# A change to a kernel

A Trainium2 kernel in Tile. Each change is traced through the code before it is run; then its result is given, and at the end why.

## The inputs

From the reference program:

~~~python
D_MODEL = 2048
BATCH = 1
SEQ = 512
DEPTH = 1
DEC_BATCH = 8
DEC_SEQ = 16
PAST_LEN = 1024
CHUNK = 64
N_META = 16
D_MIX = D_MODEL
RWKV_DIM = D_MIX // 2
HEAD_DIM = 64
RWKV_HEADS = RWKV_DIM // HEAD_DIM
DECAY_LORA = 64
AAA_LORA = 64
GATE_LORA = 160
RWKV_COLS = 3 * RWKV_DIM + DECAY_LORA + AAA_LORA + GATE_LORA
CONV_CH = D_MIX - RWKV_DIM
CONV_W = 31
IN_COLS = RWKV_COLS + 2 * CONV_CH
D_FF = 5632
FFN_CONV_W = 3
RMS_EPS = 1e-6
LN_EPS = 1e-5
GN_EPS = 1e-5 * HEAD_DIM
kernel_name = "hymba_rwkv7_conformer_convffn_stream"
_first_inputs = setup_inputs
_narrow_inputs = setup_inputs
~~~

## The kernel

This version passes the check below. Parts that the changes do not touch are left out, as marked.

~~~python
import math
from contextlib import ExitStack
import concourse.bass as bass
import concourse.tile as tile
from concourse import mybir
from concourse._compat import with_exitstack
F32 = mybir.dt.float32
F32R = mybir.dt.float32r
AF = mybir.ActivationFunctionType
ALU = mybir.AluOpType
PSUM = bass.MemoryType.PSUM
DRAM = bass.MemoryType.DRAM
P = 128
D = 2048
KT = 16
# ... lines 16 to 18 left out
TOK = 656
H0, H1 = 384, 272
W0C, W1C = 384, 288
JT = 642
JS = 514
NPAIR = 8
NCT = 8
# ... lines 26 to 30 left out
C_ID, C_BO, C_CE, C_ON, C_MK, C_W = 0, 128, 256, 384, 512, 576
HP = 600
@with_exitstack
def hymba_stream_kernel(
    ctx: ExitStack, tc: tile.TileContext,
    x_prompt, x_sample, state_shift, state_wkv, cache_conv, cache_ffn_conv, meta,
    norm_mix, w_in, tshift_mu, w0, w_decay_up, a0, w_aaa_up, w_gate_up,
# ... lines 38 to 42 left out
    pairs=NPAIR, ctiles=NCT, ffts=NFF, dbg=None,
):
    nc = tc.nc
    act = nc.scalar.activation
    TT = nc.vector.tensor_tensor
    STT = nc.vector.scalar_tensor_tensor
    w_in2, w_out2, w_up2, w_dn2 = w_in[0], w_out[0], w_ffn_up[0], w_ffn_down[0]
    cst = ctx.enter_context(tc.tile_pool(name="cst", bufs=1))
    xtp = ctx.enter_context(tc.tile_pool(name="xtp", bufs=1))
    drp = ctx.enter_context(tc.tile_pool(name="drp", bufs=1, space=DRAM))
# ... lines 53 to 55 left out
    ident = consts[:, C_ID:C_ID + P]
    bones = consts[:, C_BO:C_BO + P]
    cent = consts[:, C_CE:C_CE + P]
    ones = consts[:, C_ON:C_ON + P]
    mask64 = consts[:, C_MK:C_MK + 64]
    eps = cst.tile([P, 4], F32, name="eps")
    nc.gpsimd.memset(eps[:, 0:1], 1e-6)
    nc.gpsimd.memset(eps[:, 1:2], 64 * 1e-5)
    nc.gpsimd.memset(eps[:, 2:3], 1e-5)
    nc.gpsimd.memset(eps[:, 3:4], 0.0)
    O_NM, O_NF, O_MU, O_W0, O_A0, O_KK, O_KA, O_RK, O_LG, O_LB = 0, 16, 32, 59, 67, 75, 83, 91, 99, 107
    parA = cst.tile([P, 115], F32, name="parA")
    O_CB, O_CG, O_CBB, O_FB, O_F0 = 0, 8, 16, 24, 68
    parB = cst.tile([P, 112], F32, name="parB")
# ... lines 70 to 76 left out
    xh, xl = [None] * KT, [None] * KT
    for k in range(KT):
        xh[k] = xtp.tile([P, TOK], F32R, tag=f"xh{k}", name=f"xh{k}")
        xl[k] = xtp.tile([P, TOK], F32R, tag=f"xl{k}", name=f"xl{k}")
    class Wp:
        pool = None
    def wprep(w2, k0, nk, c0, nc_, n4=4, gain=None):
        with tc.high_priority(offset=HP):
            st = Wp.pool.tile([P, 4, P], F32, tag="wst", name="wst")
            nc.sync.dma_start(
                st[:, :nk, :nc_],
# ... lines 88 to 90 left out
            act(hi[:, :nk, :nc_], st[:, :nk, :nc_], AF.Copy)
            lo = Wp.pool.tile([P, 4, P], F32R, tag="wlo", name="wlo")
            TT(lo[:, :nk, :nc_], st[:, :nk, :nc_], hi[:, :nk, :nc_].bitcast(F32), ALU.subtract)
        return hi, lo
    def gemm(w2, krows, c0, ncol, ah, al, splits, pool=None, tag="mm"):
        pool = pool or psA
        nk = len(ah)
        outs = [pool.tile([P, 512], F32, tag=tag, name="mm") for _ in splits]
        for u in range(0, nk, 4):
            hi, lo = wprep(w2, krows + u, 4, c0, ncol)
            for (s0, s1), ps in zip(splits, outs):
                o = ps[:ncol, :s1 - s0]
                for k in range(4):
                    kk = u + k
                    h, l = hi[:, k, :ncol], lo[:, k, :ncol]
                    nc.tensor.matmul(o, h, ah[kk][:, s0:s1], start=(kk == 0), stop=False)
                    nc.tensor.matmul(o, h, al[kk][:, s0:s1], start=False, stop=False)
                    nc.tensor.matmul(o, l, ah[kk][:, s0:s1], start=False, stop=(kk == nk - 1))
        return outs
    def split_hi_lo(dst_h, dst_l, src, scale=None):
        if scale is None:
            act(dst_h, src, AF.Copy)
            TT(dst_l, src, dst_h.bitcast(F32), ALU.subtract)
        else:
            act(dst_h, src, AF.Copy, scale=scale)
            STT(dst_l, src, scale, dst_h.bitcast(F32), ALU.mult, ALU.subtract)
    with ExitStack() as st_ctx:
        sp_ = st_ctx.enter_context(tc.tile_pool(name="startp", bufs=1))
# ... lines 119 to 122 left out
        ss = sp_.tile([P, 8], F32, name="ss")
        rs = sp_.tile([P, 8], F32, name="rs")
        for i, (src, n) in enumerate(srcs):
            xt = sp_.tile([P, D], F32, tag="xt", name="xt", bufs=4)
            nc.sync.dma_start(xt[:n], src)
            junk = sp_.tile([P, D], F32, tag="junk", name="junk", bufs=1)
            act(junk[:n], xt[:n], AF.Square, accum_out=ss[:n, i:i + 1])
            act(rs[:n, i:i + 1], ss[:n, i:i + 1], AF.Sqrt, bias=eps[:n, 0:1], scale=1.0 / D)
            nc.vector.reciprocal(rs[:n, i:i + 1], rs[:n, i:i + 1])
            nc.vector.tensor_scalar(xt[:n], xt[:n], rs[:n, i:i + 1], None, ALU.mult)
            toks.append((xt, n))
        def rows_to_cols(dst, pieces, name):
            tot = max(o + ap.shape[0] for ap, o in pieces)
            t = sp_.tile([P, P], F32, tag="prow", name=name, bufs=2)
# ... lines 137 to 140 left out
            ps = psS.tile([P, 512], F32, tag="ps", name="ps_par")
            nc.tensor.transpose(ps[:, :tot], t[:tot], ident[:tot, :tot])
            nc.scalar.activation(dst, ps[:, :tot], AF.Copy)
# ... lines 144 to 146 left out
        rows_to_cols(parA[:, :], [
# ... lines 148 to 150 left out
            (rv(w0[0], 8), O_W0), (rv(a0[0], 8), O_A0), (rv(k_k[0], 8), O_KK), (rv(k_a[0], 8), O_KA),
            (r_k[0].rearrange("(r h) c -> r (h c)", h=2), O_RK),
            (rv(lnx_g[0], 8), O_LG), (rv(lnx_b[0], 8), O_LB)], "prA")
        nc.vector.tensor_scalar(omm[:], parA[:, O_MU:O_MU + 27], -1.0, 1.0, ALU.mult, ALU.add)
        nc.vector.tensor_scalar(oka[:], parA[:, O_KA:O_KA + 8], -1.0, 1.0, ALU.mult, ALU.add)
        for q in range(2):
            t = sp_.tile([P, P], F32, tag="prow", name="prS", bufs=2)
# ... lines 158 to 160 left out
            ps = psS.tile([P, 512], F32, tag="ps", name="ps_par")
            nc.tensor.transpose(ps[:, :104], t[:104], ident[:104, :104])
            act(shiftT[:, 0:26, 4 * q:4 * q + 4], ps[:, :104].rearrange("p (b r) -> p r b", b=4), AF.Copy)
        t = sp_.tile([P, P], F32, tag="prow", name="prS", bufs=2)
        nc.sync.dma_start(t[0:NB, 0:32], state_shift[0, :, 0, 26 * P:RW])
        ps = psS.tile([P, 512], F32, tag="ps", name="ps_par")
        nc.tensor.transpose(ps[:32, :NB], t[:NB, :32], ident[:NB, :NB])
        act(shiftT[0:32, 26, :], ps[:32, :NB], AF.Copy)
        fcw = ffn_conv_w[0].rearrange("t (r c) -> (t r) c", c=P)
        rows_to_cols(parB[:, :], [
            (rv(conv_b[0], 8), O_CB), (rv(conv_ln_g[0], 8), O_CG), (rv(conv_ln_b[0], 8), O_CBB),
# ... lines 172 to 176 left out
        for c0, grp in ((0, (0, 1, 2, 3)), (400, (4, 5))):
            for k in range(KT):
                ps = psS.tile([P, 512], F32, tag="ps", name="ps_x")
                o = 0
                for i in grp:
                    xt, n = toks[i]
                    nc.tensor.transpose(ps[:, o:o + n], xt[:n, k * P:(k + 1) * P], ident[:n, :n])
                    o += n
                split_hi_lo(xh[k][:, c0:c0 + o], xl[k][:, c0:c0 + o], ps[:, :o], parA[:, O_NM + k:O_NM + k + 1])
    y_d = drp.tile([NPAIR, P, JT], F32, name="y_d")
    c_d = drp.tile([NCT, P, JT], F32, name="c_d")
    ncs_d = drp.tile([P, NCT * P], F32, name="ncs_d")
    nc.sync.dma_start(new_conv_s[0, :, 0:14, :], cache_conv[0, :, 16:30, :])
    mix = ExitStack()
    psB = mix.enter_context(tc.tile_pool(name="psB", bufs=2, space=PSUM))
    wp1 = mix.enter_context(tc.tile_pool(name="wp1", bufs=3))
    rw = mix.enter_context(tc.tile_pool(name="rw", bufs=1))
    Wp.pool = wp1
    sm = rw.tile([P, 416], F32, name="sm")
    nc.gpsimd.memset(sm[:], 1.0)
    nc.gpsimd.memset(sm[:, 0:128].rearrange("p (a b) -> p a b", b=16)[:, :, 0], 0.0)
    nc.gpsimd.memset(sm[:, 128:416].rearrange("p (a b) -> p a b", b=32)[:, :, 0], 0.0)
    la = rw.tile([P, 672], F32, name="la")
    ga = rw.tile([P, 672], F32, name="ga")
    gb = rw.tile([32, 672], F32, name="gb")
    isplits = [(0, H0), (H0, TOK)]
    xbk = [rw.tile([P, 16, 2, 32], F32, name="xbka"), rw.tile([P, 10, 2, 32], F32, name="xbkb")]
    xv = [rw.tile([P, 16, 2, 32], F32, name="xva"), rw.tile([P, 10, 2, 32], F32, name="xvb")]
    ar = [rw.tile([P, 16, 2, 32], F32, name="ara"), rw.tile([P, 10, 2, 32], F32, name="arb")]
    for t in xbk + xv + ar:
        nc.gpsimd.memset(t[:], 0.0)
    lp = rw.tile([116, 32, 32], F32, name="lp")
# ... lines 209 to 218 stand in the diff
        with tc.high_priority(offset=HP):
            pb0 = rw.tile([P, 24, 17], F32, tag="pb", name="pb0", bufs=3)
            pb1 = rw.tile([P, 18, 17], F32, tag="pb", name="pb1", bufs=3)
            r = slice(0, ncol)
            act(pb0[r, :, 1:17], pss[0][r, :H0].rearrange("p (a b) -> p a b", b=16), AF.Copy)
            act(pb1[r, 0:17, 1:17], pss[1][r, :H1].rearrange("p (a b) -> p a b", b=16), AF.Copy)
        nc.gpsimd.tensor_copy(pb0[r, 0:8, 0], shiftT[r, j, :])
        nc.gpsimd.memset(pb0[r, 8, 0:1], 0.0)
        nc.gpsimd.tensor_copy(pb0[r, 9:24, 0], pb0[r, 8:23, 16])
        nc.gpsimd.tensor_copy(pb1[r, 0, 0:1], pb0[r, 23, 16:17])
        nc.gpsimd.tensor_copy(pb1[r, 1:17, 0], pb1[r, 0:16, 16])
# ... lines 230 to 233 left out
        for hf, (pb, na) in enumerate(((pb0, 24), (pb1, 18))):
            s = wt()
            sv = s[r, :na * 16].rearrange("p (a b) -> p a b", b=16)
            act(sv, pb[r, :na, 1:17], AF.Copy, scale=omm[r, j:j + 1])
            STT(sv, pb[r, :na, 0:16], parA[r, O_MU + j:O_MU + j + 1], sv, ALU.mult, ALU.add)
            res.append(s)
        return res
    HW_ = ((0, W0C), (W0C, W1C))
    def lora():
        s = proj_shift(24, P)
        for hf, (o, n) in enumerate(HW_):
            act(la[0:64, o:o + n], s[hf][0:64, :n], AF.Tanh)
            nc.vector.tensor_copy(la[64:128, o:o + n], s[hf][64:128, :n])
        s = proj_shift(25, P)
        for hf, (o, n) in enumerate(HW_):
            act(ga[:, o:o + n], s[hf][:, :n], AF.Sigmoid)
        s = proj_shift(26, 32)
        for hf, (o, n) in enumerate(HW_):
            act(gb[:, o:o + n], s[hf][0:32, :n], AF.Sigmoid)
        for j0, j1, w in ((0, 26, P), (26, 27, 32)):
            for j in range(j0, j1):
                pass
    def put(hf, dst4, blk, fn):
        if hf == 0:
            fn(dst4[:, 0:8, blk, 0:16], lambda t: t[:, 0:128].rearrange("p (a b) -> p a b", b=16))
            fn(dst4[:, 8:16, blk, :], lambda t: t[:, 128:384].rearrange("p (a b) -> p a b", b=32))
        else:
# ... lines 261 to 291 stand in the diff
            if hf == 0:
                act(sig[:, :n], ps[:, :n], AF.Sigmoid, bias=par(O_W0))
# ... lines 294 to 306 stand in the diff
            pinv = wt()
            act(pinv[:, :n], cs[:, :n], AF.Exp, scale=CDEC)
            pf = cs
            act(pf[:, :n], cs[:, :n], AF.Exp, scale=-CDEC)
            if hf == 0:
                nc.gpsimd.tensor_copy(pc[:, 0:8], pf[:, 0:128].rearrange("p (a b) -> p a b", b=16)[:, :, 15])
# ... lines 313 to 331 stand in the diff
            ep[hf] = pf
        rs_ = proj_shift(i, P)
        bon = []
        for hf, (o, n) in enumerate(HW_):
            r, k = rs_[hf], ks[hf]
            put(hf, ar[hf], 1, lambda out, sl_: TT(out, sl_(r), sl_(ep[hf]), ALU.mult))
            bn = wt("bon", 2)
            TT(bn[:, :n], r[:, :n], k[:, :n], ALU.mult)
            bon.append(bn)
        vs = proj_shift(16 + i, P)
        for hf, (o, n) in enumerate(HW_):
            v = vs[hf]
            put(hf, xv[hf], 1, lambda out, sl_: act(out, sl_(v), AF.Copy))
# ... lines 345 to 358 stand in the diff
                    nc.tensor.matmul(
                        pv[64 * pr:64 * pr + 64, sp - g0, :],
                        slot(xbk, s)[64 * h:64 * h + 64, :, :],
                        slot(ar, s)[64 * h:64 * h + 64, :, :], start=True, stop=True, skip_group_check=True)
                for r0, r1, n_ in ((0, P, min(ng, 12 - g0)), (0, 64, 1 if g0 + ng == 13 else 0)):
                    if n_ == 0:
                        continue
                    a_ = 0 if r1 == P else 12 - g0
                    mk = mask64[:r1].unsqueeze(1).to_broadcast([r1, n_, 64])
                    TT(abt[:r1, g0 + a_:g0 + a_ + n_, h], pv[:r1, a_:a_ + n_], mk, ALU.mult)
        for pr in range(2):
            nc.sync.dma_start(ld[pr].rearrange("a h s t -> s (a h) t"),
                              abt[64 * pr:64 * pr + 32, :, :, 0:32].rearrange("s a h t -> s (a h) t"))
        for g in range(2):
            nc.sync.dma_start(lp[64 * g:64 * g + 52], ld[:].rearrange("r a h s t -> (r a h) s t"))
        tp = rw.tile([116, 16, 32], F32, tag="tp", name="tp", bufs=1)
# ... lines 375 to 377 left out
            nc.gpsimd.memset(tpf[64 * g:64 * g + 52, g:g + 34 * 15 + 1:34], 1.0)
        tmp = rw.tile([116, 144], F32, tag="ttmp", name="ttmp", bufs=1)
        for s in range(31):
            J, L = s // 2 + 1, 31 - s
            tv = tmp[:, :J * L].rearrange("p (j t) -> p j t", t=L)
            TT(tv, lp[:, s:s + 1, s + 1:32].to_broadcast([116, J, L]), tp[:, :J, s:s + 1].to_broadcast([116, J, L]), ALU.mult)
            TT(tp[:, :J, s + 1:32], tp[:, :J, s + 1:32], tv, ALU.add)
        for g in range(2):
            nc.sync.dma_start(td[:].rearrange("a (j g) t -> g a j t", g=2)[g], tp[64 * g:64 * g + 52])
        tt = rw.tile([P, 26, 32], F32, tag="tt", name="tt", bufs=1)
        for pr in range(2):
# ... lines 389 to 395 stand in the diff
                sp = 2 * q + z
                hf, o = (0, 2 * sp) if sp < 8 else (1, 2 * sp - 16)
                for w, t2 in enumerate((xbk[hf], xv[hf])):
                    nc.tensor.transpose(ps[:, (2 * z + w) * P:(2 * z + w + 1) * P],
# ... lines 400 to 411 stand in the diff
            z0 = 2 * (sp % 2)
            bk, uv = bu[:, z0], bu[:, z0 + 1]
            g = psB.tile([P, 2, 512], F32, tag="g", name="g", bufs=1)
            prs = (0, 1) if sp < 12 else (0,)
# ... lines 416 to 473 stand in the diff
        act(wo[:], pst[:].rearrange("p (a b) -> p a b", b=P), AF.Copy)
        for b2 in range(2):
# ... lines 476 to 482 stand in the diff
        nc.sync.dma_start(new_wkv_p[0, 0, 2 * i:2 * i + 2].rearrange("h v k -> v h k"),
# ... lines 484 to 503 stand in the diff
            TT(yc[:, :n], yc[:, :n], ps[:, :n], ALU.mult)
            if hf == 0:
                nc.sync.dma_start(y_d[i, :, JS:JT], yc[:, 0:128])
                nc.sync.dma_start(y_d[i, :, 0:242], yc[:, 142:384])
            else:
# ... lines 509 to 515 stand in the diff
        cbs = cbt[:, 558:558 + 368].rearrange("p (b t) -> p b t", t=46)
        nc.gpsimd.memset(cbp[:, 0:30], 0.0)
        ctok = rw.tile([120, 2, P], F32, tag="ctok", name="ctok", bufs=1)
        nc.sync.dma_start(ctok[:], cache_conv[0].rearrange("(q b) t c -> (b t) q c", q=2)[:, :, c * P:(c + 1) * P]
                          if False else cache_conv[0].rearrange("b t c -> (b t) c")[:, c * P:(c + 1) * P]
                          .rearrange("(q r) c -> r q c", q=2))
        ps = ms()
        for q in range(2):
# ... lines 524 to 530 stand in the diff
        pv = gemm(w_in2, 0, RW + c * P, P, xh, xl, isplits)
        with tc.high_priority(offset=HP):
            TT(cbs[:, :, 30:46], pv[0][:, 0:128].rearrange("p (b t) -> p b t", t=16),
               sg[0][:, 0:128].rearrange("p (b t) -> p b t", t=16), ALU.mult)
            TT(cbp[:, 30:286], pv[0][:, 128:384], sg[0][:, 128:384], ALU.mult)
# ... lines 536 to 542 stand in the diff
        act(nct[:30, 0], ps[:30, 0:P], AF.Copy)
        act(nct[:, 1], ps[:, P:2 * P], AF.Copy)
        nc.sync.dma_start(new_conv_p[0, 0, :, c * P:(c + 1) * P], nct[:30, 0])
        nc.sync.dma_start(ncs_d[:, c * P:(c + 1) * P], nct[:, 1])
        acc = cv("acc")
        ap_, as_ = acc[:, 0:JS], acc[:, JS:JT].rearrange("p (b t) -> p b t", t=16)
        for d in range(CWID):
            w_ = parD[:, d * 8 + c:d * 8 + c + 1]
            ip, is_ = cbp[:, 14 + d:14 + d + JS], cbs[:, :, d:d + 16]
            if d == 0:
                b_ = parB[:, O_CB + c:O_CB + c + 1]
                nc.vector.tensor_scalar(ap_, ip, w_, b_, ALU.mult, ALU.add)
                nc.vector.tensor_scalar(as_, is_, w_, b_, ALU.mult, ALU.add)
            else:
                STT(ap_, ip, w_, ap_, ALU.mult, ALU.add)
                STT(as_, is_, w_, as_, ALU.mult, ALU.add)
        nc.sync.dma_start(c_d[c], acc[:])
        if c == 0:
            csum[0] = cv("csum")
            nc.vector.tensor_copy(csum[0][:], acc[:])
# ... lines 563 to 606 stand in the diff
        nc.sync.dma_start(dbg["la"], la[:])
        nc.sync.dma_start(dbg["ga"], ga[:])
    for i in range(NPAIR):
        if i == NPAIR - 1:
# ... lines 611 to 617 stand in the diff
        nrow = rw.tile([9, RW], F32, tag="cvx", name="nrow", bufs=1) if False else None
        for j0 in range(0, 27, 4):
            js = range(j0, min(27, j0 + 4))
            ps = ms()
            wid = 0
            for j in js:
                m = P if j < 26 else 32
                nc.tensor.transpose(ps[:9, wid:wid + m], nsh[:m, j, :], ident[:m, :m])
                wid += m
            nr = rw.tile([9, 512], F32, tag="cb", name="nr", bufs=1)
            act(nr[:, :wid], ps[:9, :wid], AF.Copy)
            nc.sync.dma_start(new_shift_s[0, :, 0, j0 * P:j0 * P + wid], nr[0:8, :wid])
            nc.sync.dma_start(new_shift_p[0, 0, :, j0 * P:j0 * P + wid], nr[8:9, :wid])
    if ctiles < NCT or pairs < NPAIR:
        if dbg is not None and "y" in dbg:
            nc.sync.dma_start(dbg["y"][0:pairs], y_d[0:pairs])
        if dbg is not None and "c" in dbg:
            nc.sync.dma_start(dbg["c"][0:ctiles], c_d[0:ctiles])
        mix.close()
        return
    nc.sync.dma_start(new_conv_s[0, :, 14:30, :], ncs_d[:].rearrange("(b t) c -> b t c", t=16))
    ch, cl = conv_norm()
    accs = []
    xs_flat = x_sample.rearrange("b t d -> (b t) d")
    for m in range(KT):
        mc = slice(m * P, (m + 1) * P)
# ... lines 644 to 657 stand in the diff
        act(xs[:, 0:2], ps[:, P:P + 2], AF.Copy)
        po = gemm(w_out2, 8, m * P, P, ch, cl, jsplits)
        t = xtp.tile([P, JT], F32, tag=f"xh{m}" if m < 8 else f"xl{m - 8}", name=f"acc{m}")
        with tc.high_priority(offset=HP):
            for (a, b), pz in zip(jsplits, po):
                TT(t[:, a:b], pz[:, :b - a], xs[:, a:b], ALU.add)
        accs.append(t)
    mix.close()
    ymp = ctx.enter_context(tc.tile_pool(name="ymp", bufs=1))
    psC = ctx.enter_context(tc.tile_pool(name="psC", bufs=5, space=PSUM))
# ... lines 668 to 670 left out
    rstd2 = ff.tile([P, JT], F32, name="rstd2")
# ... lines 672 to 674 left out
    for i in range(NPAIR):
        yt_ = ub_("yld")
        nc.sync.dma_start(yt_[:, :JT], y_d[i])
        h = ymp.tile([P, JT], F32R, tag=f"yh{i}", name=f"yh{i}")
        l = ymp.tile([P, JT], F32R, tag=f"yl{i}", name=f"yl{i}")
        split_hi_lo(h[:], l[:], yt_[:, :JT])
        yh.append(h)
        yl.append(l)
    fa = lambda name: ff.tile([P, JT], F32, tag="fa", name=name, bufs=3)
    sqs = fa("sq2")
    nh, nl = [None] * KT, [None] * KT
    late = []
    def xnew_split(m):
        if m < 8:
            h = xtp.tile([P, JT], F32R, tag=f"xh{8 + m}", name=f"nh{m}")
            l = xtp.tile([P, JT], F32R, tag=f"xl{8 + m}", name=f"nl{m}")
        else:
            h = ymp.tile([P, JT], F32R, tag=f"yh{m - 8}", name=f"nh{m}")
            l = ymp.tile([P, JT], F32R, tag=f"yl{m - 8}", name=f"nl{m}")
        split_hi_lo(h[:], l[:], accs[m][:], parA[:, O_NF + m:O_NF + m + 1])
        nh[m], nl[m] = h, l
    for m in range(KT):
        po = gemm(w_out2, 0, m * P, P, yh, yl, jsplits)
        with tc.high_priority(offset=HP):
            for (a, b), pz in zip(jsplits, po):
                TT(accs[m][:, a:b], pz[:, :b - a], accs[m][:, a:b], ALU.add)
        if m == 0:
            act(sqs[:], accs[m][:], AF.Square)
        else:
            q = fa("sqm")
            act(q[:], accs[m][:], AF.Square)
            TT(sqs[:], sqs[:], q[:], ALU.add)
# ... lines 707 to 710 left out
    for a, b in jsplits:
        ps = psC.tile([P, 512], F32, tag="dn", name="ps_r2")
        nc.tensor.matmul(ps[:, :b - a], ones, sqs[:, a:b], start=True, stop=True)
        act(rstd2[:, a:b], ps[:, :b - a], AF.Sqrt, bias=eps[:, 0:1], scale=1.0 / D)
    nc.vector.reciprocal(rstd2[:], rstd2[:])
    zsplits = [(2, 322), (322, JT)]
    gts = {}
    nfo = [None]
    def up(j):
# ... lines 720 to 722 left out
        if b4 == 0:
# ... lines 724 to 728 left out
            for q in range(4):
                nc.tensor.transpose(ps[:, q * 16:(q + 1) * 16], fct[:, q * P:(q + 1) * P], ident[:16, :16])
            act(fcT[:], ps[:, :64].rearrange("p (a b) -> p a b", b=16), AF.Copy)
            gts["fc"] = fcT
        nc.gpsimd.tensor_copy(us_[:, :, 0:2], gts["fc"][:, b4].rearrange("p (b t) -> p b t", t=2))
        pu = gemm(w_up2, 0, j * P, P, nh, nl, jsplits)
        with tc.high_priority(offset=HP):
            TT(up_[:, 0:322], pu[0][:, :322], rstd2[:, 0:322], ALU.mult)
            TT(up_[:, 322:JS], pu[1][:, 0:192], rstd2[:, 322:JS], ALU.mult)
            TT(us_[:, :, 2:18], pu[1][:, 192:320].rearrange("p (b t) -> p b t", t=16),
               rstd2[:, JS:JT].rearrange("p (b t) -> p b t", t=16), ALU.mult)
# ... lines 740 to 742 left out
        ps = psC.tile([P, 512], F32, tag="dn", name="ps_nf")
        nc.tensor.transpose(ps[:18, :P], nl18[:], ident)
        act(nfo[0][:, b4], ps[:18, :P], AF.Copy)
        if b4 == 3:
            cc = slice((j - 3) * P, (j + 1) * P)
# ... lines 748 to 750 left out
        ap_, as_ = acc[:, 2:JS], acc[:, JS:JT].rearrange("p (b t) -> p b t", t=16)
        for d in range(3):
            w_ = parB[:, O_F0 + j:O_F0 + j + 1] if d == 0 else parC[:, (d - 1) * 44 + j:(d - 1) * 44 + j + 1]
            ip, is_ = up_[:, d:d + 512], us_[:, :, d:d + 16]
            if d == 0:
                b_ = parB[:, O_FB + j:O_FB + j + 1]
                nc.vector.tensor_scalar(ap_, ip, w_, b_, ALU.mult, ALU.add)
                nc.vector.tensor_scalar(as_, is_, w_, b_, ALU.mult, ALU.add)
            else:
                STT(ap_, ip, w_, ap_, ALU.mult, ALU.add)
                STT(as_, is_, w_, as_, ALU.mult, ALU.add)
        av = acc[:, 2:JT]
        act(av, av, AF.Gelu_apprx_tanh)
        TT(av, av, rstd2[:, 2:JT], ALU.mult)
        pz = gemm(w_up2, 0, DFF + j * P, P, nh, nl, zsplits)
        with tc.high_priority(offset=HP):
            for (a, b), p_ in zip(zsplits, pz):
                TT(acc[:, a:b], acc[:, a:b], p_[:, :b - a], ALU.mult)
        gh = ff.tile([P, 640], F32R, tag="gh", name="gh", bufs=5)
        gl = ff.tile([P, 640], F32R, tag="gl", name="gl", bufs=5)
        split_hi_lo(gh[:], gl[:], av)
        gts[j] = (gh, gl)
    fin = {}
    def down(blk, last):
# ... lines 775 to 777 left out
        for m in range(KT):
            pd = gemm(w_dn2, 4 * blk, m * P, P, ghs, gls, [(0, 320), (320, 640)], pool=psC, tag="dn")
            with tc.high_priority(offset=HP):
                for a, p_ in zip((2, 322), pd):
                    TT(accs[m][:, a:a + 320], p_[:, :320], accs[m][:, a:a + 320], ALU.add)
            if last:
                final(m)
    def spare(n, name):
        if n < 16:
            return xtp.tile([P, 512], F32, tag=(f"xh{8 + n}" if n < 8 else f"xl{n}"), name=name)
        n -= 16
        return ymp.tile([P, 512], F32, tag=(f"yh{n}" if n < 8 else f"yl{n - 8}"), name=name)
    def final(m):
        g4, q = divmod(m, 4)
        if m == 0:
            fin["ss"] = ff.tile([P, 5, 16], F32, tag="fss", name="fss", bufs=1)
            fin["fn"] = []
            for z in range(4):
                t = spare(20 + z, f"fnb{z}")
                nc.sync.dma_start(t[:], final_norm[z * 512:(z + 1) * 512].partition_broadcast(P))
                fin["fn"].append(t)
# ... lines 799 to 802 left out
        for grp in ((0, 1, 2, 3), (4,)):
            ps = psC.tile([P, 512], F32, tag="dn", name="ps_f")
            for n, i in enumerate(grp):
                a = 2 + 128 * i
                nc.tensor.transpose(ps[:, n * P:(n + 1) * P], accs[m][:, a:a + P], ident)
            for n, i in enumerate(grp):
                junk = ff.tile([P, P], F32, tag="junk2", name="junk2", bufs=2)
                act(junk[:], ps[:, n * P:(n + 1) * P], AF.Square, accum_out=fin["ss"][:, i, m:m + 1])
                TT(fin["y"][i, g4][:, q * P:(q + 1) * P], ps[:, n * P:(n + 1) * P],
# ... lines 812 to 819 left out
    nc.vector.tensor_reduce(rf[:], fin["ss"][:], mybir.AxisListType.X, ALU.add)
    act(rf[:], rf[:], AF.Sqrt, bias=eps[:, 0:1], scale=1.0 / D)
    nc.vector.reciprocal(rf[:], rf[:])
    ys_flat = y_sample.rearrange("b t d -> (b t) d")
    for i in range(5):
        for g4 in range(4):
# ... lines 826 to 828 left out
            else:
                act(t[:], t[:], AF.Copy, scale=rf[:, i:i + 1])
            cc = slice(g4 * 512, (g4 + 1) * 512)
            dst = y_prompt[0, i * P:(i + 1) * P, cc] if i < 4 else ys_flat[:, cc]
            nc.sync.dma_start(dst, t[:])
_INS = ["x_prompt", "x_sample", "state_shift", "state_wkv", "cache_conv", "cache_ffn_conv", "meta",
        "norm_mix", "w_in", "tshift_mu", "w0", "w_decay_up", "a0", "w_aaa_up", "w_gate_up",
# ... lines 836 to 839 left out
def _shape_consts():
# ... lines 841 to 843 left out
    blk = np.kron(np.eye(2), np.ones((64, 64)))
# ... lines 845 to 852 left out
def kernel(**inputs):
# ... lines 854 to 861 left out
    for name, a in feeds:
        arrays[f"in_{name}_dram"] = a
        args.append(nc.dram_tensor(f"in_{name}_dram", a.shape, _mybir.dt.from_np(a.dtype), kind="ExternalInput").ap())
    for i, shape in enumerate(_OUTS):
        args.append(nc.dram_tensor(f"out_{i}_dram", shape, _mybir.dt.float32, kind="ExternalOutput").ap())
# ... lines 867 to 870 left out
~~~

## The check

Each version is built for the chip and then run in the instruction-level simulator with its race detector on. The run must end, and the outputs must be finite and agree with the reference within bounds. A version can fail by a data race, a semaphore race, a deadlock, NaN or inf, wrong values, a read of memory that it has not written, or a refusal by the build. The simulator fills memory that was never written with NaN and refuses most reads of bytes that still belong to an earlier tile. Tile gives a tile its slot at its first write; tiles of one tag take their slots in the order in which the code first writes them, while other ready work may be reordered; a deadlock over slots is found when the kernel is built. The race detector takes semaphore waits and drains, with what follows from them, as order. Queue order serves between TensorE's matmuls and transposes, except in the row-tile case below; on another engine it does not order a compute instruction's write after an earlier compute instruction's read, whatever the distance. It also counts as data races, when nothing orders them, two engines on one PSUM bank and 32-partition quadrant, reads included; two matmuls from different row tiles of one tiling mode into one bank and quadrant; and two Pool instructions in which different Q7 cores both read or both write the same 16 partitions, the cores being counted from each operand's start partition. A wait on an engine's compute instruction covers its earlier compute instructions. Most reads of SBUF or PSUM bytes last written under another tensor's name are refused, padding included.

## Change 1, to the kernel above

~~~diff
--- before.py
+++ after.py
@@ -209,10 +209,12 @@
     nc.gpsimd.memset(lp[:], 0.0)
     abt = rw.tile([P, 13, 2, 64], F32, name="abt")
     nc.gpsimd.memset(abt[64:128, 12], 0.0)
-    def wt(tag="w", bufs=9):
+    def wt(tag="w", bufs=8):
         return rw.tile([P, 384], F32, tag=tag, name=tag, bufs=bufs)
     def ms():
-        return psB.tile([P, 512], F32, tag="ms", name="ms", bufs=2)
+        return psB.tile([P, 512], F32, tag="ma", name="ma", bufs=1)
+    def mb():
+        return psB.tile([P, 512], F32, tag="mb", name="mb", bufs=2)
     def proj_shift(j, ncol):
         c0 = j * P
         pss = gemm(w_in2, 0, c0, ncol, xh, xl, isplits)
@@ -261,31 +263,27 @@
             fn(dst4[:, 0:9, blk, :], lambda t: t[:, 0:288].rearrange("p (a b) -> p a b", b=32))
     def pair(i):
         cs_ = slice(i * P, (i + 1) * P)
-        wda = rw.tile([P, P], F32, tag="wda", name="wda", bufs=2)
+        wda = rw.tile([P, P], F32, tag="wda", name="wda", bufs=1)
         nc.sync.dma_start(wda[0:64], w_decay_up[0, :, cs_])
         nc.sync.dma_start(wda[64:128], w_aaa_up[0, :, cs_])
-        wga = rw.tile([P, P], F32, tag="wga", name="wga", bufs=1)
-        wgb = rw.tile([32, P], F32, tag="wgb", name="wgb", bufs=1)
-        nc.sync.dma_start(wga[:], w_gate_up[0, 0:128, cs_])
-        nc.sync.dma_start(wgb[:], w_gate_up[0, 128:160, cs_])
         rkb = rw.tile([P, P], F32, tag="rkb", name="rkb", bufs=1)
         nc.vector.tensor_scalar(rkb[:], bones, parA[:, O_RK + i:O_RK + i + 1], None, ALU.mult)
         par = lambda o: parA[:, o + i:o + i + 1]
-        sl = rw.tile([P, 4, P], F32, tag="st", name="sl", bufs=2)
-        for b2 in range(2):
-            for h in range(2):
-                nc.sync.dma_start(sl[64 * b2:64 * b2 + 64, :, 64 * h:64 * h + 64],
-                                  state_wkv[0].rearrange("(q b) h v k -> b h v q k", b=2)[b2, 2 * i + h])
-        s0 = rw.tile([P, 8, 64], F32, tag="st", name="s0", bufs=2)
-        pst = ms()
-        for q in range(4):
-            nc.tensor.transpose(pst[:, q * P:(q + 1) * P], sl[:, q, :], ident)
-        act(s0[:], pst[:].rearrange("p (a b) -> p a b", b=64), AF.Copy)
-        pc = rw.tile([P, 26], F32, tag="pc", name="pc", bufs=1)
+        pc = rw.tile([P, 26], F32, tag="pc", name="pc", bufs=2)
         ks = proj_shift(8 + i, P)
         ep = [None, None]
         for hf, (o, n) in enumerate(HW_):
             k = ks[hf]
+            kk = wt()
+            act(kk[:, :n], k[:, :n], AF.Copy, scale=par(O_KK))
+            sq = wt()
+            act(sq[:, :n], k[:, :n], AF.Square, scale=par(O_KK))
+            ps = ms()
+            nc.tensor.matmul(ps[:, :n], bones, sq[:, :n], start=True, stop=True)
+            act(sq[:, :n], ps[:, :n], AF.Sqrt)
+            nc.vector.tensor_scalar(sq[:, :n], sq[:, :n], 1e-12, None, ALU.max)
+            nc.vector.reciprocal(sq[:, :n], sq[:, :n])
+            TT(kk[:, :n], kk[:, :n], sq[:, :n], ALU.mult)
             ps = ms()
             nc.tensor.matmul(ps[:, :n], wda[0:64], la[0:64, o:o + n], start=True, stop=True)
             sig = wt()
@@ -294,13 +292,13 @@
             else:
                 act(sig[:, :H1], ps[:, :H1], AF.Sigmoid, bias=par(O_W0))
                 nc.gpsimd.memset(sig[:, H1:n], 0.0)
-            cs = wt()
-            nc.vector.tensor_tensor_scan(cs[:, :n], sm[:, 0:n] if hf == 0 else sm[:, 128:128 + n], sig[:, :n],
-                                         0.0, ALU.mult, ALU.add)
             ps = ms()
             nc.tensor.matmul(ps[:, :n], wda[64:128], la[64:128, o:o + n], start=True, stop=True)
             a = wt()
             act(a[:, :n], ps[:, :n], AF.Sigmoid, bias=par(O_A0))
+            cs = wt()
+            nc.vector.tensor_tensor_scan(cs[:, :n], sm[:, 0:n] if hf == 0 else sm[:, 128:128 + n], sig[:, :n],
+                                         0.0, ALU.mult, ALU.add)
             TT(sig[:, :n], cs[:, :n], sig[:, :n], ALU.subtract)
             pp = sig
             act(pp[:, :n], sig[:, :n], AF.Exp, scale=-CDEC)
@@ -313,19 +311,9 @@
                 nc.gpsimd.tensor_copy(pc[:, 8:16], pf[:, 128:384].rearrange("p (a b) -> p a b", b=32)[:, :, 31])
             else:
                 nc.gpsimd.tensor_copy(pc[:, 16:25], pf[:, 0:288].rearrange("p (a b) -> p a b", b=32)[:, :, 31])
-            kk = wt()
-            act(kk[:, :n], k[:, :n], AF.Copy, scale=par(O_KK))
-            sq = wt()
-            act(sq[:, :n], k[:, :n], AF.Square, scale=par(O_KK))
-            ps = ms()
-            nc.tensor.matmul(ps[:, :n], bones, sq[:, :n], start=True, stop=True)
-            act(sq[:, :n], ps[:, :n], AF.Sqrt)
-            nc.vector.tensor_scalar(sq[:, :n], sq[:, :n], 1e-12, None, ALU.max)
-            nc.vector.reciprocal(sq[:, :n], sq[:, :n])
-            TT(kk[:, :n], kk[:, :n], sq[:, :n], ALU.mult)
-            TT(sq[:, :n], kk[:, :n], a[:, :n], ALU.mult)
-            put(hf, xbk[hf], 0, lambda out, sl_: TT(out, sl_(sq), sl_(pinv), ALU.mult))
             put(hf, ar[hf], 0, lambda out, sl_: STT(out, sl_(kk), -1.0, sl_(pp), ALU.mult, ALU.mult))
+            TT(kk[:, :n], kk[:, :n], a[:, :n], ALU.mult)
+            put(hf, xbk[hf], 0, lambda out, sl_: TT(out, sl_(kk), sl_(pinv), ALU.mult))
             act(a[:, :n], a[:, :n], AF.Identity, bias=oka[:, i:i + 1], scale=par(O_KA))
             TT(k[:, :n], k[:, :n], a[:, :n], ALU.mult)
             put(hf, xbk[hf], 1, lambda out, sl_: TT(out, sl_(k), sl_(pinv), ALU.mult))
@@ -345,14 +333,32 @@
             ps = ms()
             nc.tensor.matmul(ps[:, :n], rkb[:], bon[hf][:, :n], start=True, stop=True)
             TT(bon[hf][:, :n], ps[:, :n], v[:, :n], ALU.mult)
+        return pc, bon
+    def slot(t2, s):
+        return t2[0][:, s] if s < 16 else t2[1][:, s - 16]
+    def core(i, pc, bon):
+        cs_ = slice(i * P, (i + 1) * P)
+        par = lambda o: parA[:, o + i:o + i + 1]
+        wga = rw.tile([P, P], F32, tag="wga", name="wga", bufs=1)
+        wgb = rw.tile([32, P], F32, tag="wgb", name="wgb", bufs=1)
+        nc.sync.dma_start(wga[:], w_gate_up[0, 0:128, cs_])
+        nc.sync.dma_start(wgb[:], w_gate_up[0, 128:160, cs_])
+        sl = rw.tile([P, 4, P], F32, tag="st", name="sl", bufs=2)
+        for b2 in range(2):
+            for h in range(2):
+                nc.sync.dma_start(sl[64 * b2:64 * b2 + 64, :, 64 * h:64 * h + 64],
+                                  state_wkv[0].rearrange("(q b) h v k -> b h v q k", b=2)[b2, 2 * i + h])
+        s0 = rw.tile([P, 8, 64], F32, tag="st", name="s0", bufs=2)
+        pst = mb()
+        for q in range(4):
+            nc.tensor.transpose(pst[:, q * P:(q + 1) * P], sl[:, q, :], ident)
+        act(s0[:], pst[:].rearrange("p (a b) -> p a b", b=64), AF.Copy)
         ld = drp.tile([2, 13, 2, 32, 32], F32, tag="ld", name="ld", bufs=2)
         td = drp.tile([52, 32, 32], F32, tag="td", name="td", bufs=2)
-        def slot(t2, s):
-            return t2[0][:, s] if s < 16 else t2[1][:, s - 16]
         for g0 in range(0, 13, 8):
             ng = min(8, 13 - g0)
             for h in range(2):
-                ps = ms()
+                ps = mb()
                 pv = ps[:].rearrange("p (a c) -> p a c", c=64)
                 for s in range(2 * g0, min(25, 2 * (g0 + ng))):
                     sp, pr = divmod(s, 2)
@@ -389,7 +395,7 @@
             nc.sync.dma_start(tt[64 * pr:64 * pr + 32], td[26 * pr:26 * pr + 26].rearrange("a c t -> c a t"))
         bus = {}
         def make_bu(q):
-            ps = ms()
+            ps = mb()
             bu = rw.tile([P, 4, P], F32, tag="bu", name="bu", bufs=3)
             m = min(2, 13 - 2 * q)
             for z in range(m):
@@ -400,12 +406,62 @@
                                         t2[:, o:o + 2].rearrange("p a b c -> p (a b c)"), ident)
             act(bu[:, :2 * m], ps[:, :2 * m * P].rearrange("p (a c) -> p a c", c=P), AF.Copy)
             bus[q] = bu
+        def wv(tag, name, bufs):
+            return rw.tile([P, 384], F32, tag=tag, name=name, bufs=bufs)
+        yf = [wv("yf", "yf0", 2), wv("yf", "yf1", 2)]
+        v2 = lambda t: t.rearrange("p (h c) -> p h c", h=2)
+        hs = [slice(0, 64), slice(64, 128)]
+        mm = lambda o_, l_, r_, st_, sp_: nc.tensor.matmul(o_, l_, r_, start=st_, stop=sp_, skip_group_check=True)
+        make_bu(0)
+        make_bu(1)
+        g = psB.tile([P, 2, 512], F32, tag="g", name="g", bufs=1)
+        for s in range(8):
+            sp, pr = divmod(s, 2)
+            o = 64 * pr
+            for h in range(2):
+                mm(g[o:o + 64, h, sp * 64:sp * 64 + 64], slot(ar, s)[hs[h], :, :], s0[hs[h], s, :], sp == 0, False)
+            for h in range(2):
+                mm(g[o:o + 32, h, sp * 64:sp * 64 + 64], abt[o + 32:o + 64, sp, h, 0:32],
+                   bus[sp // 2][o + 32:o + 64, 2 * (sp % 2) + 1, hs[h]], False, False)
+        zs8 = rw.tile([P, 2, 256], F32, tag="z8", name="zs8", bufs=1)
+        for pr in range(2):
+            o = 64 * pr
+            act(zs8[o:o + 32], g[o:o + 32, :, 0:256], AF.Copy)
+        for s in range(8):
+            sp, pr = divmod(s, 2)
+            o = 64 * pr
+            for h in range(2):
+                mm(g[o:o + 32, h, 256 + sp * 64:320 + sp * 64], tt[o:o + 32, 2 * sp + h, :],
+                   zs8[o:o + 32, h, sp * 64:sp * 64 + 64], sp == 0, True)
+        for pr in range(2):
+            o = 64 * pr
+            for q in range(2):
+                act(bus[q][o:o + 32].rearrange("p (z w) (h c) -> p z w h c", w=2, h=2)[:, :, 1],
+                    g[o:o + 32, :, 256 + q * 128:384 + q * 128].rearrange("p h (z c) -> p z h c", z=2), AF.Copy)
+        ps = mb()
+        for s in range(8):
+            sp, pr = divmod(s, 2)
+            o = 64 * pr
+            bu = bus[sp // 2]
+            z0 = 2 * (sp % 2)
+            for h in range(2):
+                mm(ps[hs[h], s * 64:s * 64 + 64], bu[o:o + 64, z0, hs[h]], bu[o:o + 64, z0 + 1, hs[h]], True, True)
+            for h in range(2):
+                mm(g[o + 32:o + 64, h, sp * 64:sp * 64 + 64], abt[o:o + 64, sp, h, 32:64],
+                   bu[o:o + 64, z0 + 1, hs[h]], False, True)
+        TT(s0[:], ps[:].rearrange("p (b c) -> p b c", c=64), s0[:], ALU.add)
+        TT(s0[:], s0[:], pc[:, 0:8].unsqueeze(2).to_broadcast([P, 8, 64]), ALU.mult)
+        yt8 = rw.tile([P, 4, 2, 64], F32, tag="z8", name="yt8", bufs=1)
+        act(yt8[:], g[:, :, 0:256].rearrange("p h (z c) -> p z h c", z=4), AF.Copy)
+        psy = mb()
+        for sp in range(4):
+            nc.tensor.transpose(psy[:, sp * P:(sp + 1) * P], yt8[:, sp].rearrange("p h c -> p (h c)"), ident)
+        act(yf[0][:, 0:128].rearrange("p (a b) -> p a b", b=16),
+            psy[:].rearrange("p (s c) -> p s c", c=64)[:, :, 32:48], AF.Copy)
         S = rw.tile([P, 64], F32, tag="S", name="S", bufs=3)
         nc.gpsimd.memset(S[:], 0.0)
-        yf = [wt(), wt()]
-        make_bu(0)
-        psy = None
-        for sp in range(13):
+        make_bu(2)
+        for sp in range(4, 13):
             if sp % 2 == 0 and sp + 2 < 13:
                 make_bu(sp // 2 + 1)
             bu = bus[sp // 2]
@@ -416,58 +472,38 @@
             for pr in prs:
                 s = 2 * sp + pr
                 o = 64 * pr
-                Sin = s0[:, s, :] if s < 8 else S[:]
+                spc = rw.tile([P, 64], F32, tag="spc", name="spc", bufs=2)
+                nc.gpsimd.tensor_scalar(spc[:], S[:], pc[:, s:s + 1], None, ALU.mult)
                 zs = rw.tile([P, P], F32, tag="zs", name="zs", bufs=2)
                 for h in range(2):
-                    hh = slice(64 * h, 64 * h + 64)
-                    nc.tensor.matmul(g[o:o + 64, h, 0:64], slot(ar, s)[hh, :, :], Sin[hh], start=True, stop=False,
-                                     skip_group_check=True)
+                    mm(g[o:o + 64, h, 0:64], slot(ar, s)[hs[h], :, :], S[hs[h]], True, False)
                 for h in range(2):
-                    hh = slice(64 * h, 64 * h + 64)
-                    nc.tensor.matmul(g[o:o + 32, h, 0:64], abt[o + 32:o + 64, sp, h, 0:32], uv[o + 32:o + 64, hh],
-                                     start=False, stop=False, skip_group_check=True)
-                v2 = lambda t: t.rearrange("p (h c) -> p h c", h=2)
-                nc.vector.tensor_copy(v2(zs[o:o + 32]), g[o:o + 32, :, 0:64])
+                    mm(g[o:o + 32, h, 0:64], abt[o + 32:o + 64, sp, h, 0:32], uv[o + 32:o + 64, hs[h]], False, False)
+                act(v2(zs[o:o + 32]), g[o:o + 32, :, 0:64], AF.Copy)
                 for h in range(2):
-                    hh = slice(64 * h, 64 * h + 64)
-                    nc.tensor.matmul(g[o:o + 32, h, 64:128], tt[o:o + 32, 2 * sp + h, :],
-                                     zs[o:o + 32, hh], start=True, stop=True, skip_group_check=True)
+                    mm(g[o:o + 32, h, 64:128], tt[o:o + 32, 2 * sp + h, :], zs[o:o + 32, hs[h]], True, True)
                 nc.vector.tensor_copy(v2(uv[o:o + 32]), g[o:o + 32, :, 64:128])
-                ps = psB.tile([P, 512], F32, tag="s", name="s", bufs=1)
                 for h in range(2):
-                    hh = slice(64 * h, 64 * h + 64)
-                    nc.tensor.matmul(ps[hh, 0:64], bk[o:o + 64, hh], uv[o:o + 64, hh], start=True, stop=True,
-                                     skip_group_check=True)
-                if s < 8:
-                    TT(s0[:, s, :], ps[:, 0:64], s0[:, s, :], ALU.add)
-                    nc.vector.tensor_scalar(s0[:, s, :], s0[:, s, :], pc[:, s:s + 1], None, ALU.mult)
-                else:
-                    spc = rw.tile([P, 64], F32, tag="spc", name="spc", bufs=2)
-                    nc.vector.tensor_scalar(spc[:], S[:], pc[:, s:s + 1], None, ALU.mult)
-                    S2 = rw.tile([P, 64], F32, tag="S", name="S", bufs=3)
-                    STT(S2[:], ps[:, 0:64], pc[:, s:s + 1], spc[:], ALU.mult, ALU.add)
-                    S = S2
+                    mm(g[o + 32:o + 64, h, 0:64], abt[o:o + 64, sp, h, 32:64], uv[o:o + 64, hs[h]], False, True)
                 for h in range(2):
-                    hh = slice(64 * h, 64 * h + 64)
-                    nc.tensor.matmul(g[o + 32:o + 64, h, 0:64], abt[o:o + 64, sp, h, 32:64], uv[o:o + 64, hh],
-                                     start=False, stop=True, skip_group_check=True)
+                    mm(g[hs[h], 0, 128:192], bk[o:o + 64, hs[h]], uv[o:o + 64, hs[h]], True, True)
+                S2 = rw.tile([P, 64], F32, tag="S", name="S", bufs=3)
+                STT(S2[:], g[:, 0, 128:192], pc[:, s:s + 1], spc[:], ALU.mult, ALU.add)
+                S = S2
             yt = rw.tile([P, P], F32, tag="yt", name="yt", bufs=2)
             rows = P if sp < 12 else 64
-            act(yt[:rows].rearrange("p (h c) -> p h c", h=2), g[:rows, :, 0:64], AF.Copy)
-            if sp in (0, 4, 8, 12):
-                psy = ms()
+            act(v2(yt[:rows]), g[:rows, :, 0:64], AF.Copy)
+            if sp % 4 == 0:
+                psy = mb()
             q = sp % 4
             nc.tensor.transpose(psy[:, q * P:q * P + rows], yt[:rows], ident[:rows, :rows])
-            if sp == 3:
-                v_ = psy[:].rearrange("p (s c) -> p s c", c=64)[:, :, 32:48]
-                act(yf[0][:, 0:128].rearrange("p (a b) -> p a b", b=16), v_, AF.Copy)
-            elif sp in (7, 11):
+            if sp in (7, 11):
                 v_ = psy[:].rearrange("p (s c) -> p s c", c=64)[:, :, 32:64]
                 d_ = yf[0][:, 128:384] if sp == 7 else yf[1][:, 0:256]
                 act(d_.rearrange("p (a b) -> p a b", b=32), v_, AF.Copy)
             elif sp == 12:
                 act(yf[1][:, 256:272], psy[:, 32:48], AF.Copy)
-        pst = ms()
+        pst = mb()
         for q in range(4):
             nc.tensor.transpose(pst[:, q * P:(q + 1) * P], s0[:, 2 * q:2 * q + 2, :].rearrange("p a b -> p (a b)"), ident)
         wo = rw.tile([P, 4, P], F32, tag="st", name="wo", bufs=2)
@@ -476,7 +512,7 @@
             for h in range(2):
                 nc.sync.dma_start(new_wkv_s[0].rearrange("(q b) h v k -> b h v q k", b=2)[b2, 2 * i + h],
                                   wo[64 * b2:64 * b2 + 64, :, 64 * h:64 * h + 64])
-        pst = ms()
+        pst = mb()
         nc.tensor.transpose(pst[:64, :P], S[:], ident)
         wo2 = rw.tile([64, P], F32, tag="st", name="wo2", bufs=2)
         act(wo2[:], pst[:64, :P], AF.Copy)
@@ -484,20 +520,20 @@
                           wo2[:].rearrange("v (h k) -> v h k", k=64))
         for hf, n in ((0, H0), (1, H1)):
             y = yf[hf]
-            ps = ms()
+            ps = mb()
             nc.tensor.matmul(ps[:, :n], cent, y[:, :n], start=True, stop=True)
-            sq = wt()
+            sq = wv("gn", "gn", 1)
             act(sq[:, :n], ps[:, :n], AF.Square)
             yc = y
             act(yc[:, :n], ps[:, :n], AF.Copy)
-            ps = ms()
+            ps = mb()
             nc.tensor.matmul(ps[:, :n], bones, sq[:, :n], start=True, stop=True)
             act(sq[:, :n], ps[:, :n], AF.Sqrt, bias=eps[:, 1:2], scale=1.0 / 64)
             nc.vector.reciprocal(sq[:, :n], sq[:, :n])
             TT(yc[:, :n], yc[:, :n], sq[:, :n], ALU.mult)
             act(yc[:, :n], yc[:, :n], AF.Identity, bias=par(O_LB), scale=par(O_LG))
             TT(yc[:, :n], yc[:, :n], bon[hf][:, :n], ALU.add)
-            ps = ms()
+            ps = mb()
             o = HW_[hf][0]
             nc.tensor.matmul(ps[:, :n], wga[:], ga[:, o:o + n], start=True, stop=False)
             nc.tensor.matmul(ps[:, :n], wgb[:], gb[:, o:o + n], start=False, stop=True)
@@ -509,7 +545,7 @@
                 nc.sync.dma_start(y_d[i, :, 242:JS], yc[:, 0:272])
     csum = [None]
     def cv(name):
-        return rw.tile([P, JT], F32, tag="cv", name=name, bufs=4)
+        return rw.tile([P, JT], F32, tag="cv", name=name, bufs=2)
     def conv(c):
         cbt = rw.tile([P, 558 + 8 * 46], F32, tag="cb", name="cbt", bufs=1)
         cbp = cbt[:, 0:558]
@@ -524,7 +560,7 @@
             nc.tensor.transpose(ps[:, q * 120:(q + 1) * 120], ctok[:, q, :], ident[:120, :120])
         act(cbs[:, :, 0:30], ps[:, 0:240].rearrange("p (b t) -> p b t", t=30), AF.Copy)
         pg = gemm(w_in2, 0, RW + 1024 + c * P, P, xh, xl, isplits)
-        sg = [wt(), wt()]
+        sg = [wt("sg", 2), wt("sg", 2)]
         with tc.high_priority(offset=HP):
             act(sg[0][:, :H0], pg[0][:, :H0], AF.Sigmoid)
             act(sg[1][:, :H1], pg[1][:, :H1], AF.Sigmoid)
@@ -536,7 +572,7 @@
             TT(cbp[:, 286:558], pv[1][:, :H1], sg[1][:, :H1], ALU.mult)
         ps = ms()
         nc.tensor.transpose(ps[:30, 0:P], cbp[:, 528:558], ident)
-        cn = wt()
+        cn = wt("sg", 2)
         nc.gpsimd.tensor_copy(cn[:, :P].rearrange("p (b t) -> p b t", t=16), cbs[:, :, 30:46])
         nc.tensor.transpose(ps[:, P:2 * P], cn[:, :P], ident)
         nct = rw.tile([P, 2, P], F32, tag="nct", name="nct", bufs=1)
@@ -563,44 +599,39 @@
         else:
             TT(csum[0][:], csum[0][:], acc[:], ALU.add)
     jsplits = [(0, 322), (322, JT)]
-    def ones_sum(src, n_splits):
-        outs = []
-        for a, b in n_splits:
+    def conv_norm():
+        ch = [xtp.tile([P, JT], F32R, tag=f"xh{8 + c}", name=f"ch{c}") for c in range(NCT)]
+        cl = [xtp.tile([P, JT], F32R, tag=f"xl{8 + c}", name=f"cl{c}") for c in range(NCT)]
+        stats = []
+        for a, b in jsplits:
+            n = b - a
             ps = ms()
-            nc.tensor.matmul(ps[:, :b - a], ones, src[:, a:b], start=True, stop=True)
-            outs.append(ps)
-        return outs
-    def conv_norm():
-        mean = cv("mean")
-        for (a, b), ps in zip(jsplits, ones_sum(csum[0], jsplits)):
-            act(mean[:, a:b], ps[:, :b - a], AF.Copy, scale=1.0 / 1024)
-        sq = None
+            nc.tensor.matmul(ps[:, :n], ones, csum[0][:, a:b], start=True, stop=True)
+            mean = wt("sg", 2)
+            act(mean[:, :n], ps[:, :n], AF.Copy, scale=1.0 / 1024)
+            sq = rw.tile([P, 384], F32, tag="pb", name="csq", bufs=3)
+            for c in range(NCT):
+                ct = wt()
+                nc.sync.dma_start(ct[:, :n], c_d[c, :, a:b])
+                TT(ct[:, :n], ct[:, :n], mean[:, :n], ALU.subtract)
+                act(sq[:, :n] if c == 0 else ct[:, :n], ct[:, :n], AF.Square)
+                if c:
+                    TT(sq[:, :n], sq[:, :n], ct[:, :n], ALU.add)
+            ps = ms()
+            nc.tensor.matmul(ps[:, :n], ones, sq[:, :n], start=True, stop=True)
+            act(sq[:, :n], ps[:, :n], AF.Sqrt, bias=eps[:, 2:3], scale=1.0 / 1024)
+            nc.vector.reciprocal(sq[:, :n], sq[:, :n])
+            stats.append((mean, sq))
         for c in range(NCT):
-            ct = cv("ct")
-            nc.sync.dma_start(ct[:], c_d[c])
-            TT(ct[:], ct[:], mean[:], ALU.subtract)
-            if c == 0:
-                sq = cv("sqs")
-                act(sq[:], ct[:], AF.Square)
-            else:
-                act(ct[:], ct[:], AF.Square)
-                TT(sq[:], sq[:], ct[:], ALU.add)
-        rst = cv("rst")
-        for (a, b), ps in zip(jsplits, ones_sum(sq, jsplits)):
-            act(rst[:, a:b], ps[:, :b - a], AF.Sqrt, bias=eps[:, 2:3], scale=1.0 / 1024)
-        nc.vector.reciprocal(rst[:], rst[:])
-        ch, cl = [], []
-        for c in range(NCT):
-            ct = cv("ct")
-            nc.sync.dma_start(ct[:], c_d[c])
-            TT(ct[:], ct[:], mean[:], ALU.subtract)
-            TT(ct[:], ct[:], rst[:], ALU.mult)
-            act(ct[:], ct[:], AF.Silu, bias=parB[:, O_CBB + c:O_CBB + c + 1], scale=parB[:, O_CG + c:O_CG + c + 1])
-            h = xtp.tile([P, JT], F32R, tag=f"xh{8 + c}", name=f"ch{c}")
-            l = xtp.tile([P, JT], F32R, tag=f"xl{8 + c}", name=f"cl{c}")
-            split_hi_lo(h[:], l[:], ct[:])
-            ch.append(h)
-            cl.append(l)
+            for (a, b), (mean, rst) in zip(jsplits, stats):
+                n = b - a
+                ct = wt()
+                nc.sync.dma_start(ct[:, :n], c_d[c, :, a:b])
+                TT(ct[:, :n], ct[:, :n], mean[:, :n], ALU.subtract)
+                TT(ct[:, :n], ct[:, :n], rst[:, :n], ALU.mult)
+                act(ct[:, :n], ct[:, :n], AF.Silu, bias=parB[:, O_CBB + c:O_CBB + c + 1],
+                    scale=parB[:, O_CG + c:O_CG + c + 1])
+                split_hi_lo(ch[c][:, a:b], cl[c][:, a:b], ct[:, :n])
         return ch, cl
     lora()
     if dbg is not None and "la" in dbg:
@@ -611,7 +642,7 @@
             if NCT - 1 < ctiles:
                 conv(NCT - 1)
         if i < pairs:
-            pair(i)
+            core(i, *pair(i))
         if i < NPAIR - 1 and i < ctiles:
             conv(i)
     if pairs == NPAIR:
@@ -644,14 +675,14 @@
         xr = rw.tile([P, 5, P], F32, tag="cb", name="xr", bufs=1)
         nc.sync.dma_start(xr[:, 0:4], x_prompt[0].rearrange("(a p) d -> p a d", p=P)[:, :, mc])
         nc.sync.dma_start(xr[:, 4], xs_flat[:, mc])
-        xm = rw.tile([2, P], F32, tag="xm", name="xm", bufs=2)
+        xm = rw.tile([2, P], F32, tag="xm", name="xm", bufs=1)
         nc.sync.dma_start(xm[:], meta[14:16, mc])
         xs = cv("xs")
-        ps = ms()
+        ps = mb()
         for a in range(4):
             nc.tensor.transpose(ps[:, a * P:(a + 1) * P], xr[:, a, :], ident)
         act(xs[:, 2:JS], ps[:], AF.Copy)
-        ps = ms()
+        ps = mb()
         nc.tensor.transpose(ps[:, 0:P], xr[:, 4, :], ident)
         nc.tensor.transpose(ps[:, P:P + 2], xm[:], ident[:2, :2])
         act(xs[:, JS:JT], ps[:, 0:P], AF.Copy)
~~~

### Trace

1. The diff, hunk by hunk.
- Tag `w` drops from 9 to 8 slots. PSUM tag `ms` (2 bufs) becomes `ma` (1) and `mb` (2).
- `wda` gets 1 buf and `pc` 2. The gate and state loads leave `pair`. The `kk`/`sq` block moves to the loop head.
- The scan moves after `a`. `kk` is multiplied by `a` in place, after the `ar` put.
- `pair` returns `pc, bon`. New `core` holds the loads, `mb` tiles, `ld`, `td`.
- `make_bu` uses `mb`.
- New batched sample path: `g` `[P,2,512]`, tags `yf`, `z8`, PSUM `ps`, `psy`.
- The loop runs `sp` 4 to 12. `spc` moves to GpSimd and the `zs` copy to ScalarE. The state product goes to `g[hs[h], 0, 128:192]`; tag `s` is gone.
- The tail uses `mb` and tag `gn`. `cv` gets 2 bufs, tag `sg` 2.
- `conv_norm` works per split with tags `sg`, `pb`, `w`.
- `core(i, *pair(i))`; `xm` 1 buf; `mb` in the output loop.

2. PSUM count. Before, `psB` held `ms` 2 + `g` 2 + `s` 1 = 5 banks. Now it holds `ma` 1 + `mb` 2 + `g` 2 = 5. The demand is unchanged. SBUF: `w` saves 1536 B and `cv` 2 × 2568 = 5136 B. New are `yf` 3072, `gn` 1536, `sg` 3072, `z8` 2048. The growth is about 2 KiB; the total cannot be formed, since pool lines are left out.

3. Do 8 slots of `w` suffice? At `hf=0`: `ks` 2, then `kk`, `sq`, `sig`, `a`, `cs`, `pinv` make 8. Only `cs` (`ep[0]`) and the two `ks` tiles outlive the trip. At `hf=1`: `ks` 2, `ep[0]`, then `kk`, `sq`, `sig`, `a`, `cs` make 8. `sq` ends at `TT(kk[:, :n], kk[:, :n], sq[:, :n], ALU.mult)`, so `pinv` takes its slot. `rs_` adds 2 to `ks` 2 and `ep` 2, which makes 6. No shortage.

4. The arithmetic of `pair`. `ar` block 0 reads `kk` before `TT(kk, kk, a)` overwrites it, and `xbk` block 0 then takes `kk*a*pinv`, as before, when `sq` carried `kk*a`. `ma` with one slot: each `ps` is read out before the next `ms()` is written. In `conv`, one `ps` takes two transposes with `cn` between them. `cn` needs an `sg` slot, which is freed by the `TT` reads of `sg[0]`, and those do not depend on `ma`.

5. The first batch into `g`. Head `h` is bank `h`. With `s=0`, `start=True` on partitions 0:64, columns 0:64; `s=1` does the same on 64:128. The Trainium skill, page PSUM — Partial Sum Buffer, states that a first matmul clears the written-bits of the whole bank on the quadrants it writes, and that later ones overwrite where clear and add where set. So `s=2` (`sp=1`, columns 64:128, `start=False`) overwrites, and the `abt` matmul adds on `o:o+32`. `s=7` behaves alike at columns 192:256. Row tiles: for `s=0`, bank 0 quadrant 0 takes rows 0:64 and then rows 32:64 (64-row and 32-row shapes, so different tiling modes). For `s=1`, the output lies in quadrants 2 and 3, where the 32-row matmul always uses rows 96:128 and the 64-row one `hs[h]`. Each mode keeps one row tile per bank and quadrant.

6. The `tt` matmuls write `g[o:o+32, h, 256+...]` with `start` at `sp==0`. This clears the bits of quadrant 0 or 2 only, after `zs8` has copied columns 0:256. Quadrants 1 and 3 keep their bits for the later `g[o+32:o+64]` accumulation. In quadrant 2 this 32-row matmul uses rows 64:96 where the earlier one used 96:128. It reads `zs8`, whose `act` waited on those earlier matmuls, so the pair is ordered.

7. The state products of the batch: `mm(ps[hs[h], s * 64:s * 64 + 64], bu[o:o + 64, z0, hs[h]], bu[o:o + 64, z0 + 1, hs[h]], True, True)`, with `ps = mb()` one bank for all eight `s`.
- `s=0, h=0`: operand rows 0:64, output partitions 0:64, columns 0:64.
- `s=1, h=0`: `o=64`, operand rows 64:128, output partitions 0:64, columns 64:128.
Both are 64×64 matmuls, from row tiles 0 and 64, into quadrants 0 and 1 of one bank. The same skill page says different row tiles may not access one bank at once and that software must synchronise them; it warns that disjoint columns still collide.

8. Does any wait separate `s=0` from `s=1`? Between them TensorE issues `s=0, h=1` and two `g` matmuls. These wait on the ScalarE copies out of `g`. `s=1` waits on the `act` that writes `bus[0][64:96]`. That `act` depends on the `tt` matmuls, all issued before `s=0`. No wait on TensorE leads back to the completion of the `s=0` product. Tile gives two TensorE writes into one tile queue order only, and the check does not accept queue order across row tiles of one tiling mode in one bank and quadrant. The old code took a fresh `psB.tile(..., tag="s", bufs=1)` per `s`, and the VectorE read `TT(s0[:, s, :], ps[:, 0:64], ...)` released the slot before the next product. That wait left with the removed block. The first reader now is the `TT(s0[:], ps[:]...)` after the loop. The pair is unordered at `i=0`, and again for every change of `pr` up to `s=7`.

9. The prompt loop. At `sp=4, pr=1, h=0`, the state read uses rows 0:64 into `g[64:128, 0]`. The previous product wrote `g[64:128, 0, 128:192]` from rows 0:64, and the new matmul waits on `S2`, whose `STT` read it. Within `pr=1`, the product for `h=1` uses rows 64:128 into quadrants 2 and 3 of bank 0. It waits on the `uv` copy, which follows from `zs` and the state read, so these are ordered. One values question remains. At `pr=1` the `h=0` product has `start=True` on quadrants 0 and 1 of bank 0 and clears bits only; columns 0:64 there are complete. At `pr=0`, the `h=1` product clears quadrants 2 and 3 before `pr=1` starts them afresh. The accumulation into `g[o+32:o+64]` was moved ahead of the product, so no partial sum is lost.

10. Slots in `core`. `bu` has 3: `make_bu(0)`, `(1)`, `(2)`, then `(3)` at `sp=4`, after `bus[0]` ends in the batch. `sp=10` makes `bus[6]`, and `sp=12` reads it. `z8` has 1: `yt8` follows the last `tt` matmul. `mb` has 2: `psy` lives from `sp=4` to 7 beside one `make_bu` tile. `st` has 2: `sl` ends before `wo`, and `s0` before `wo2`.

11. `conv_norm` keeps two `mean` in `sg` (2 slots) and two `sq` in `pb` (3 slots). 384 × 4 = 1536 B fits under `pb0`'s 24 × 17 × 4 = 1632 B. `cv` holds `csum` and `acc`, then `xs`. `spc` on GpSimd has only SBUF operands, with `S` and `pc` both starting at partition 0.

12. Weighing. The printed lines show no slot deadlock and no wrong value. The SBUF total cannot be summed, so a refusal stays possible but small. The pair in steps 7 and 8 is unordered on every schedule of the printed dependencies and is met in the first `core`. The forecast is a PSUM bank conflict between matmuls of different row tiles in `ps`, reported as a data race.

Verdict before the run: it fails with a data race (chance of passing: 10 in 100).

### Result

The version failed with a data race.

~~~text
PsumBankConflict: PSUM bank conflict (core 0): PE WRITE(mb_1622) and the earlier PE WRITE(mb_1622) both use PSUM bank 5, partitions 0-31, and nothing orders them: the earlier instruction is PE instruction #1072 and engine PE is only synchronized with PE instructions through #1068. PSUM collision: two Tensor Engine matmuls from different row tiles (stationary operands at SBUF partitions 0 and 64, tiling mode 64x64) write the same PSUM bank quadrant (partitions 0-63 and 0-63) without ordering. The PE array runs different row tiles of one tiling mode concurrently; on trn2 this is NRT error 1004 (PSUM_COLLISION) at 4 or more fp32 columns per matmul and silently wrong sums at 1-2 columns.
Prior Instruction I-1623 :  PE Matmult wait:S[Activation_49]>=152 out=[dt.float32@mb_1622_set:[[512, 64], [1, 64]]] in=[dt.float32@bu_1553_set+128:[[512, 64], [1, 64]], dt.float32@bu_1553_set:[[512, 64], [1, 64]]] start_tensor_calc=True stop_tensor_calc=True tile_size=(64, 64) tile_position=(0, 0) 
Current Instruction I-1627 :  PE Matmult wait:S[Activation_49]>=154 out=[dt.float32@mb_1622_set+64:[[512, 64], [1, 64]]] in=[dt.float32@bu_1553_set+32896:[[512, 64], [1, 64]], dt.float32@bu_1553_set+32768:[[512, 64], [1, 64]]] start_tensor_calc=True stop_tensor_calc=True tile_size=(64, 64) tile_position=(64, 0) 
~~~

## Trying a fix

Steps 7 and 8 found it: I-1623 is the `s=0, h=0` product at tile position (0, 0), I-1627 the `s=1, h=0` product at (64, 0), both in `mb_1622`. PE is synchronized only through #1068, short of #1072. Each `pr` needs its own bank.

~~~diff
--- before.py
+++ after.py
@@ -439,5 +439,5 @@
                 act(bus[q][o:o + 32].rearrange("p (z w) (h c) -> p z w h c", w=2, h=2)[:, :, 1],
                     g[o:o + 32, :, 256 + q * 128:384 + q * 128].rearrange("p h (z c) -> p z h c", z=2), AF.Copy)
-        ps = mb()
+        pss = [mb(), mb()]
         for s in range(8):
             sp, pr = divmod(s, 2)
@@ -446,9 +446,11 @@
             z0 = 2 * (sp % 2)
             for h in range(2):
-                mm(ps[hs[h], s * 64:s * 64 + 64], bu[o:o + 64, z0, hs[h]], bu[o:o + 64, z0 + 1, hs[h]], True, True)
+                mm(pss[pr][hs[h], sp * 64:sp * 64 + 64], bu[o:o + 64, z0, hs[h]], bu[o:o + 64, z0 + 1, hs[h]], True, True)
             for h in range(2):
                 mm(g[o + 32:o + 64, h, sp * 64:sp * 64 + 64], abt[o:o + 64, sp, h, 32:64],
                    bu[o:o + 64, z0 + 1, hs[h]], False, True)
-        TT(s0[:], ps[:].rearrange("p (b c) -> p b c", c=64), s0[:], ALU.add)
+        for pr in range(2):
+            sv = s0[:, pr:pr + 7:2, :]
+            TT(sv, pss[pr][:, 0:256].rearrange("p (b c) -> p b c", c=64), sv, ALU.add)
         TT(s0[:], s0[:], pc[:, 0:8].unsqueeze(2).to_broadcast([P, 8, 64]), ALU.mult)
         yt8 = rw.tile([P, 4, 2, 64], F32, tag="z8", name="yt8", bufs=1)
~~~

Each bank now receives 64-row products from one row tile only, and the two additions cover the even and odd slots of `s0`. The pair takes both `mb` slots: the `make_bu` tiles are read out before it, and `psy` waits for the additions, so no slot cycle appears. PSUM and SBUF totals stay as they were. The prompt loop's products are ordered through `S2`. The later code has not yet run, so a hidden fault remains the main risk. Chance of passing: 77 in 100.

The patched version passed the check.

The pass confirms that one bank for each `pr` removes the reported race; the patched version was not run on a chip. The patch cures the fault: each bank takes these products from one row tile. The sentence "Each `pr` needs its own bank" is stricter than the rule: a wait that orders the products of different row tiles would do as well. It gives up one free `mb` slot during the batch, since `psy` now needs a slot that an addition has released, and it splits one VectorE addition in two. No printed line asks for another mend.

## Why change 1 failed

The rule comes from the message and from the Trainium skill, page PSUM — Partial Sum Buffer, which agree: different row tiles of one tiling mode must not write one bank and quadrant unordered. In the passing kernel each `s` took a fresh tag `s` tile with `bufs=1`, and its VectorE read released that tile before the products of the next `s`. At this width the skill page gives error 1004 on trn2 when the two overlap.

The trace in hindsight. Steps 7 and 8 decided it: they named the pair of products and traced the wait to matmuls issued before the first one. Step 2's "about 2 KiB" does not follow from the figures it lists: 3072 + 1536 + 3072 + 2048 − 1536 − 5136 = 3056 B. Counting `wda` (−512), `xm` (−512) and `pc` (+104), which step 2 left out, gives 2136 B, so its total holds although its list does not add up to it. Step 2 left the SBUF total open because pool lines are left out; the patched version built and ran, so space sufficed. The trace named no second fault; the patch touches only the state products and their addition, so the accesses of steps 5, 6 and 9 stand in the patched version.

To carry over. When a loop of per-item matmuls is batched into one PSUM tile, check the operands' start partition for each trip. If it moves to another row tile of the same tiling mode while the outputs share a 32-partition quadrant, each row tile needs its own bank, or a wait that reaches the earlier matmul or an explicit drain.
